# A change to a kernel

A Trainium2 kernel in Tile. Each change is traced through the code before it is run; then its result is given, and at the end why.

## The inputs

From the reference program:

~~~python
D_MODEL = 1024
BATCH = 1
SEQ = 1024
DEPTH = 1
DEC_BATCH = 8
DEC_SEQ = 8
PAST_LEN = 8192
PAGE_SIZE = 128
MIX_WIDTH = D_MODEL
W_A = MIX_WIDTH // 4
W_B = MIX_WIDTH // 4
W_C = MIX_WIDTH // 4
W_D = MIX_WIDTH - W_A - W_B - W_C
CONV_W = 4
RG_HEADS = 4
RG_HD = W_A // RG_HEADS
RG_C = 8.0
SSD_HEAD_DIM = 64
SSD_HEADS = W_B // SSD_HEAD_DIM
SSD_GROUPS = 2
SSD_STATE = 64
SSD_CHUNK = 64
SSD_BC = SSD_GROUPS * SSD_STATE
SSD_CONV_CH = W_B + 2 * SSD_BC
GDN_HEAD_DIM = 64
GDN_HEADS = W_C // GDN_HEAD_DIM
GDN_CHUNK = 64
GDN_CONV_CH = 3 * W_C
S5_GROUP = 16
S5_GROUPS = W_D // S5_GROUP
S5_STATE = 64
ALPHA = (2.0 * DEPTH) ** 0.25
BETA_OUT = (8.0 * DEPTH) ** -0.25
IN_SPLITS = (W_A, W_A,
             SSD_CONV_CH, SSD_HEADS, W_B,
             GDN_CONV_CH, GDN_HEADS, GDN_HEADS, W_C,
             W_D, W_D)
IN_COLS = sum(IN_SPLITS)
kernel_name = "hybrid_rglru_ssd_gdn_s5_step"
F32 = jnp.float32
_first_inputs = setup_inputs
_narrow_inputs = setup_inputs
~~~

The reference program's inputs, by name, type and shape:

~~~text
x_prompt: float32 [1, 1024, 1024]
x_sample: float32 [8, 8, 1024]
cache_rglru_conv: float32 [1, 8, 3, 256]
state_rglru: float32 [1, 8, 256]
cache_ssd_conv: float32 [1, 8, 3, 512]
state_ssd: float32 [1, 8, 4, 64, 64]
cache_gdn_conv: float32 [1, 8, 3, 768]
state_gdn: float32 [1, 8, 4, 64, 64]
state_s5_re: float32 [1, 8, 16, 64]
state_s5_im: float32 [1, 8, 16, 64]
w_in: float32 [1, 1024, 2828]
w_out: float32 [1, 1024, 1024]
ln_g: float32 [1, 1024]
ln_b: float32 [1, 1024]
rg_conv_w: float32 [1, 4, 256]
rg_conv_b: float32 [1, 256]
rg_gate_a_w: float32 [1, 4, 64, 64]
rg_gate_a_b: float32 [1, 256]
rg_gate_x_w: float32 [1, 4, 64, 64]
rg_gate_x_b: float32 [1, 256]
rg_lambda: float32 [1, 256]
ssd_conv_w: float32 [1, 4, 512]
ssd_conv_b: float32 [1, 512]
ssd_dt_bias: float32 [1, 4]
ssd_a_log: float32 [1, 4]
ssd_d: float32 [1, 4]
ssd_norm_w: float32 [1, 256]
gdn_conv_w: float32 [1, 4, 768]
gdn_conv_b: float32 [1, 768]
gdn_dt_bias: float32 [1, 4]
gdn_a_log: float32 [1, 4]
gdn_norm_w: float32 [1, 64]
s5_lambda_re: float32 [1, 16, 64]
s5_lambda_im: float32 [1, 16, 64]
s5_log_dt: float32 [1, 16]
s5_b_re: float32 [1, 16, 64, 16]
s5_b_im: float32 [1, 16, 64, 16]
s5_c_re: float32 [1, 16, 16, 64]
s5_c_im: float32 [1, 16, 16, 64]
s5_d: float32 [1, 256]
s5_glu_w: float32 [1, 256, 256]
s5_glu_b: float32 [1, 256]
~~~

## The kernel

This version passes the check below. Parts that the changes do not touch are left out, as marked.

~~~python
import math
from contextlib import ExitStack
import concourse.bass as bass
import concourse.tile as tile
from concourse import mybir
from concourse._compat import with_exitstack
F32 = mybir.dt.float32
F32R = mybir.dt.float32r
F16 = mybir.dt.float16
BF = mybir.dt.bfloat16
I32 = mybir.dt.int32
AF = mybir.ActivationFunctionType
OP = mybir.AluOpType
AX = mybir.AxisListType.X
PS = bass.MemoryType.PSUM
DR = bass.MemoryType.DRAM
P = 128
NP = 1024
NS = 64
T = NP + NS
CL = NP + 88
SW = CL + 3
NB = 8
ALPHA = 2.0 ** 0.25
BLOCKS = ((0, 320), (320, 704), (704, 1088))
C_AX, C_AG, C_XBC, C_DT, C_BG, C_QKV, C_BD, C_CG, C_DU, C_DG = (
# ... lines 27 to 32 left out
def hybrid_step(ctx, tc, I, O, dbg=None):
    nc = tc.nc
    mm = nc.tensor.matmul
    tr = nc.tensor.transpose
    act = nc.scalar.activation
    V = nc.vector
    G = nc.gpsimd
    tt, ts, stt = V.tensor_tensor, V.tensor_scalar, V.scalar_tensor_tensor
# ... lines 41 to 53 stand in the diff
        uid[0] += 1
        return f"{s}_{uid[0]}"
    def const(shape, dt=F32, name="c"):
        n = nm(name)
        return con.tile(shape, dt, name=n, tag=n)
    def strip(pool, dt=F32, name="s"):
        return pool.tile([P, SW], dt, name=nm(name), tag="s")
    def tmp(name="t", dt=F32):
        return bp.tile([P, 256], dt, name=nm(name), tag="t")
    def tmp2(name="u", dt=F32):
# ... lines 64 to 72 stand in the diff
    def bc(ap, n):
        return ap.unsqueeze(2).to_broadcast([ap.shape[0], ap.shape[1], n])
# ... lines 75 to 78 left out
    def load_x(i, x):
        n = NS if i == 0 else P
# ... lines 81 to 102 stand in the diff
        return his, los
# ... lines 104 to 109 left out
    xh = xp.tile([P, 8, T], F32R, name="xh", tag="xh")
    xl = xp.tile([P, 8, T], F32R, name="xl", tag="xl")
    for i in range(9):
        x, n = load_x(i, strip(cs, name="x"))
        c0 = 0 if i == 0 else NS + P * (i - 1)
        for q in range(2):
            px = bank("px")
# ... lines 117 to 170 left out
    at = [0]
# ... lines 172 to 175 left out
    for key, k in (("gdn_conv_w", 6), ("ssd_conv_w", 4)):
        add_rows(key, I[key].rearrange("j (t c) -> (j t) c", c=P), 4 * k)
    for key, k in (("gdn_conv_b", 6), ("ssd_conv_b", 4), ("rg_gate_a_b", 2), ("rg_gate_x_b", 2), ("s5_glu_b", 2)):
# ... lines 179 to 185 left out
    for key in ("rg_conv_b", "rg_lambda", "ssd_norm_w"):
# ... lines 187 to 193 left out
    def col(key, i):
        return pcol[:, rows[key] + i:rows[key] + i + 1]
    hv = const([P, 20], F32, "hv")
    for i, key in enumerate(("ssd_dt_bias", "gdn_dt_bias", "ssd_a_log", "gdn_a_log", "ssd_d")):
# ... lines 198 to 202 left out
    order = [("cache_gdn_conv", i) for i in range(6)] + [("cache_ssd_conv", i) for i in range(4)] + [
        ("cache_rglru_conv", i) for i in range(2)]
    for q in range(3):
        ct = tmp("cc")
        for j in range(4):
            key, i = order[4 * q + j]
            G.dma_start(ct[24 * j:24 * j + 24, :P], I[key].rearrange("b r (t c) -> t (b r) c", c=P)[i])
        pc = bank("pc")
        tr(pc[:, :96], ct[:96, :P], idf[:96, :96])
        V.tensor_copy(ccol[:, q], pc[:, :96])
# ... lines 213 to 228 stand in the diff
        if flip[0]:
            act(dst, src, AF.Copy)
        else:
            V.tensor_copy(dst, src)
    def gemm_strip(c0, key, i, pool):
        s = strip(pool, name="z")
        G.memset(s[:, 0:3], 0.0)
        G.tensor_copy(seqs(s[:, 1027:SW])[:, :, 0:3], cached(key, i))
        def evac(a, b, o):
            if a == 0:
                copy_out(seqs(s[:, 1027:SW])[:, :, 3:11], toks(o[:, :NS]))
# ... lines 240 to 246 stand in the diff
        act(acc[:, :CL], s[:, :CL], AF.Identity, bias=col(bkey, i), scale=col(wkey, i))
        for j in range(1, 4):
            stt(acc[:, :CL], s[:, j:j + CL], col(wkey, j * nt + i), acc[:, :CL], OP.mult, OP.add)
        return acc
    def keep_tail(s, dst):
        G.tensor_copy(dst[:, 0:3], s[:, 1024:1027])
        G.tensor_copy(dst[:, 3:27].rearrange("p (b e) -> p b e", e=3), seqs(s[:, 1027:SW])[:, :, 8:11])
    def silu_compact(s, acc):
        a0, s0 = seqs(acc[:, NP:CL])[:, :, 3:11], toks(s[:, 0:NS])
        act(s0, a0, AF.Tanh)
        act(s[:, NS:T], acc[:, :NP], AF.Tanh)
        stt(s0, s0, 1.0, a0, OP.add, OP.mult)
        stt(s[:, NS:T], s[:, NS:T], 1.0, acc[:, :NP], OP.add, OP.mult)
    def new_tails():
        return tmp("tails")[:, :162].rearrange("p (t e) -> p t e", e=27)
    def store_tails(gt, nt, oi):
        t = 0
        while t < nt:
            n = min(4, nt - t)
            pt = bank("pt")
            for j in range(n):
                tr(pt[:27, j * P:(j + 1) * P], gt[:, t + j], idf)
            o = tmp2("tl")
            copy_out(o[:27, :n * P], pt[:27, :n * P])
            nc.sync.dma_start(O[oi][0, 0, :, t * P:(t + n) * P], o[0:3, :n * P])
            nc.sync.dma_start(O[oi + 8][0].rearrange("b r c -> (b r) c")[:, t * P:(t + n) * P], o[3:27, :n * P])
            t += n
    def softplus(x, n):
        nx = small([P, n], name="nx")
# ... lines 276 to 280 left out
        ts(nx, x, 0.0, None, op0=OP.max)
# ... lines 282 to 292 left out
    def exp_fine(o, x, n):
        magic = 1.5 * 2.0 ** 23
        xc = small([P, n], name="xc")
# ... lines 296 to 322 left out
            tt(o if i == 3 else y, y, b, OP.mult)
# ... lines 324 to 330 stand in the diff
            o = ps[:, :268]
            for k in range(8):
                mm(o, xh[:, k, c0:c0 + P], whi[k], start=(k == 0), stop=False)
                mm(o, xl[:, k, c0:c0 + P], whi[k], start=False, stop=False)
                mm(o, xh[:, k, c0:c0 + P], wlo[k], start=False, stop=(k == 7))
            t = tmp("bg")
            act(t, o[:, 4:260], AF.Tanh, scale=0.5)
            stt(t, t, 1.0, o[:, 4:260], OP.add, OP.mult)
# ... lines 339 to 341 left out
    def decays(x, bias, na):
# ... lines 343 to 350 left out
        ps = bank("ac")
# ... lines 352 to 355 left out
        ac = const([P, 9, 4], F32, "ac")
        acf = ac.rearrange("p a b -> p (a b)")
        V.tensor_copy(acf, ps[:, 0:36])
        nac = const([P, 9, 4], F32, "nac")
# ... lines 360 to 366 left out
        tt(ed.rearrange("p a b -> p (a b)"), ps[:, 40:76], nacf, OP.add)
        act(ed, ed, AF.Exp)
        return dt, ac, nac, ea, el, ed
# ... lines 370 to 372 left out
    ud_d = [dr.tile([P, 8, 136], F32, name=f"dud{i}", tag=f"dud{i}") for i in range(2)]
    yd_d = [dr.tile([P, 8, 136], F32, name=f"ydd{i}", tag=f"ydd{i}") for i in range(2)]
    zd_d = [dr.tile([P, T], F32, name=f"zdd{i}", tag=f"zdd{i}") for i in range(2)]
    def s5(dp):
# ... lines 377 to 383 stand in the diff
            kw = dict(zip("abc", sh))
            for j, (u, v, op) in enumerate((((a[0], b[0]), (a[1], b[1]), OP.add if conj else OP.subtract),
                                            ((a[0], b[1]), (a[1], b[0]), OP.subtract if conj else OP.add))):
                x, y = (dt_("cm")[:, :n].rearrange(d, **kw) for _ in range(2))
# ... lines 388 to 390 left out
        pk = bank("s5p")
        for j, key in enumerate(("s5_lambda_re", "s5_lambda_im")):
# ... lines 393 to 407 left out
        for j, key in enumerate(("s5_b_re", "s5_b_im")):
# ... lines 409 to 481 left out
        sq = small([P, 2, 8], name="sq")
# ... lines 483 to 491 left out
        for j, key in enumerate(("s5_c_re", "s5_c_im")):
# ... lines 493 to 508 left out
        for j, key in enumerate(("state_s5_re", "state_s5_im")):
# ... lines 510 to 516 left out
        def sums(hf):
# ... lines 518 to 523 left out
            lg = strip(dp, name="lg")[:, :1024].rearrange("p (r q m) -> p r q m", r=2, q=4)
# ... lines 525 to 537 left out
        def lags(hf):
            tz = strip(dp, name="tz")[:, :1024].rearrange("p (g t i) -> p g t i", g=8, t=8)
            for tp in range(2):
                pt = bank("tz")
# ... lines 542 to 546 left out
        def outs(hf):
            q0 = 4 * hf
            lo = strip(dp, name="lo")[:, :1024].rearrange("p (r q t i) -> p r q t i", r=2, q=4, t=8)
# ... lines 550 to 552 left out
            for j, (u, v) in enumerate((((pa[0], ce[0]), (pa[1], ce[1])), ((pa[0], ce[2]), (pa[1], ce[0])))):
# ... lines 554 to 556 left out
                G.tensor_tensor(lo[:, j], x, y, OP.subtract)
            return lo.rearrange("p r q t i -> p r q (t i)")
        def table(hf):
            q0 = 4 * hf
            tab = strip(dp, name="tab")[:, :1024].rearrange("p (r q c) -> p r q c", r=2, q=4)
            for j in range(2):
                G.tensor_copy(tab[:, j, :, 0], u8[:, j, q0:q0 + 4])
            s = 1
            while s < P:
                cmul(tuple(tab[:, j, :, s:2 * s] for j in range(2)), tuple(tab[:, j, :, 0:s] for j in range(2)),
# ... lines 567 to 583 stand in the diff
                pv = bank("G")[:, :272].rearrange("p (r c) -> p r c", r=2)
                for r_ in range(2):
                    for g in range(2):
                        mm(pv[g * 64:(g + 1) * 64, r_], lg[:, r_, q, g * 64:(g + 1) * 64], U[:, 2 * q + g], start=True, stop=True)
                act(g_[:, :, q], pv, AF.Copy)
            gp = g_[:, :, :, 8:]
            gd = strip(dp, name="gd")[:, :1024].rearrange("p (r q c) -> p r q c", r=2, q=4)
            cmul((gd[:, 0], gd[:, 1]), tab, (gp[:, 0], gp[:, 1]), [4, P], V, G, conj=True)
            for q in range(4):
                for r_ in range(2):
                    V.tensor_tensor_scan(gd[:, r_, q], mag8[:, q0 + q:q0 + q + 1].to_broadcast([P, P]), gd[:, r_, q], 0.0, OP.mult, OP.add)
            H = strip(dp, name="H")[:, :1096].rearrange("p (r q c) -> p r q c", r=2, q=4)
            V.memset(H[:, :, :, 8:9], 0.0)
            for r_ in range(2):
                G.tensor_copy(H[:, r_, :, 0:8], hin[:, r_].rearrange("p (b q) -> p q b", q=8)[:, q0:q0 + 4])
            cmul((H[:, 0, :, 9:], H[:, 1, :, 9:]), tab, (gd[:, 0], gd[:, 1]), [4, P], V, G)
            for r_ in range(2):
                G.tensor_copy(sf[:, r_, 64 + q0:64 + q0 + 4], H[:, r_, :, 136])
            a8 = tuple(bc(pw[:, r_, 8, q0:q0 + 4], 8) for r_ in range(2))
            hs = dt_("hs")[:, :64].rearrange("p (r q b) -> p r q b", r=2, q=4)
            cmul((hs[:, 0], hs[:, 1]), a8, (H[:, 0, :, 0:8], H[:, 1, :, 0:8]), [4, 8])
            for r_ in range(2):
                tt(sf[:, r_, 0:64].rearrange("p (b q) -> p q b", q=8)[:, q0:q0 + 4], hs[:, r_], g_[:, r_, :, 0:8], OP.add)
            ys = strip(dp, name="ys")[:, :T].rearrange("p (g c) -> p g c", g=8)
            tzf = tz.rearrange("p g t i -> p g (t i)")
            ysv = ys.rearrange("p (q g) c -> p g q c", g=2)
            for q in range(0, 4, 2):
                for g2 in range(2):
                    sl = slice(g2 * 64, (g2 + 1) * 64)
                    pv = bank("y")[:, :272].rearrange("p (q c) -> p q c", q=2)
                    for j in range(2):
                        g = 2 * (q + j) + g2
                        mm(pv[:, j], tzf[:, g], U[:, g], start=True, stop=False)
                        mm(pv[:, j], lo[sl, 0, q + j], H[sl, 0, q + j, 0:136], start=False, stop=False)
                        mm(pv[:, j], lo[sl, 1, q + j], H[sl, 1, q + j, 0:136], start=False, stop=True)
                    act(ysv[:, g2, q:q + 2], pv, AF.Gelu)
            nc.sync.dma_start(yd_d[hf], ys)
            yt = strip(dp, name="yt")[:, :T].rearrange("p (t c) -> p t c", t=8)
# ... lines 622 to 640 stand in the diff
        o = tmp("sfo")
        V.tensor_copy(o[:72], pt[:72, :256])
# ... lines 643 to 647 left out
        yts = (y0, y1)
        for f in range(2):
            s = strip(dp, name="sg")
            for a, b in BLOCKS:
                pb = bank("glu")
                for k in range(2):
                    mm(pb[:, :b - a], glu[:, k, f * P:(f + 1) * P], yts[k][:, a:b], start=(k == 0), stop=(k == 1))
# ... lines 655 to 669 stand in the diff
    def h4(z):
# ... lines 671 to 677 stand in the diff
        dt, ac, nac, ea, el, ed = decays(raw[:, :, 8:12], hv[:, 4:8], nega[:, 4:8])
# ... lines 679 to 683 left out
        def norms(tiles):
            ps = bank("ssq")
            pv = ps[:, :36].rearrange("p (c h) -> p c h", h=4)
            for hp, s in enumerate(tiles):
                z = strip(cc, name="sq")
                act(z[:, :T], s[:, :T], AF.Square)
                for ti in range(9):
                    c0, n = chunk_cols(ti)
# ... lines 692 to 705 left out
        V.memset(S, 0.0)
# ... lines 707 to 713 stand in the diff
                tr(pk[:n, (2 + hp) * P:(3 + hp) * P], v[hp][:, c], idf)
            kh = r1("kh", "kh", 1)
# ... lines 716 to 743 stand in the diff
            nb = n // 64
            ah = f16("ah", "ah", 512, 2).rearrange("p (h t) -> p h t", h=4)
            al = f16("al", "ah2", 512, 2).rearrange("p (h t) -> p h t", h=4)
            V.tensor_copy(ah[:n, :, :n], A[:n, :, :n])
            G.tensor_tensor(al[:n, :, :n], A[:n, :, :n], ah[:n, :, :n], OP.subtract)
            def blocks():
                for b in range(nb):
                    yield slice(b * 64, b * 64 + 64)
# ... lines 752 to 761 stand in the diff
                t_ = pk(f16("T", "T", 256, 2))
                tt(t_[:n], pt[:n], lev[:n, l].unsqueeze(1).to_broadcast([n, 4, 64]), OP.mult)
                if l == 0:
                    mm(px[:n].rearrange("p (a t) -> p a t", t=64), idh[:n, :n], idq.to_broadcast([n, 8, 64]), start=True, stop=False, skip_group_check=True)
                pX, pY = pk(px[:, :256]), pk(px[:, 256:])
                for h in range(4):
                    for s in blocks():
                        mm(pX[s, h], idp[s] if Y is None else Y[s, h], t_[s, h], start=False, stop=False, skip_group_check=True)
# ... lines 770 to 786 stand in the diff
                    mm(pF[s, h], E[s, h], Y[s, h], start=True, stop=True)
            Yf = wk.tile([P, 4, P], F32, name=nm("Yf"), tag="py", bufs=4)
            lo, hi = slice(0, 64), slice(64, P)
            if nb == 2:
                for h in range(4):
# ... lines 792 to 801 stand in the diff
                act(x1[hi], pT_[hi], AF.Copy, scale=-1.0)
                for h in range(4):
# ... lines 804 to 809 stand in the diff
            vt, kd, Pm, Y = d["vt"], d["kd"], d["P"], d["Y"]
            first = ti == 1
            R = vt
            if not first:
                if ti == 0:
                    KS = [h4(bank("ks")[:n, :256]) for _ in range(2)]
                    ks = lambda h: KS[h % 2][:, h // 2]
                    qs = lambda h: KS[h % 2][:, 2 + h // 2]
                    S0s = strip(up, name="S0")[:, :1024].rearrange("p (z b v) -> p z b v", z=2, b=8)
# ... lines 819 to 841 left out
                R = r1("R")
                for h in range(4):
                    stt(h4(R)[:n, h], ks(h), nea[:n, ti, h:h + 1], h4(vt)[:n, h], OP.mult, OP.add)
# ... lines 845 to 855 stand in the diff
                    e = r1("elx")[:NS, :P]
# ... lines 857 to 860 left out
                    ps = bank("dS")
                    for hh in range(2):
                        h = 2 * hp + hh
                        wm = wk.tile([P, 4, P], F32, name=nm("wm"), tag="g", bufs=3).rearrange("p h t -> p (h t)").rearrange("p (b v) -> p b v", b=8)
                        tt(wm[:NS], h4(W)[:NS, h].unsqueeze(1).to_broadcast([NS, 8, 64]), bc(selq, 64), OP.mult)
                        mm(ps[hh * 64:hh * 64 + 64], kd[:NS, h * 64:(h + 1) * 64], wm[:NS].rearrange("p b v -> p (b v)"), start=True, stop=True)
                    G.tensor_tensor(S0[hp], S0[hp], bc(els, 64), OP.mult)
                    tt(S0[hp], S0[hp], ps.rearrange("p (b v) -> p b v", b=8), OP.add)
                    nc.sync.dma_start(O[15][0].rearrange("b (z hh) k v -> z (hh k) b v", hh=2)[hp], S0[hp])
            else:
                ps = bank("dS")
                for hp in range(2):
                    mm(ps[:, hp * P:(hp + 1) * P], kd[:, hp * P:(hp + 1) * P], W[:, hp * P:(hp + 1) * P], start=True, stop=True)
                for hp in range(2):
                    for hh in range(2):
# ... lines 876 to 881 stand in the diff
            o = r1("o")
            if first:
# ... lines 884 to 890 stand in the diff
            tt(m_[:n], m_[:n], rq2[:n, ti], OP.mult)
            ts(m_[:n], m_[:n], eps6, None, op0=OP.add)
# ... lines 893 to 919 stand in the diff
        drow = const([P, 4, 64], F32, "drow")
# ... lines 921 to 926 left out
        def chunk(ti):
            c0, n = chunk_cols(ti)
            c = slice(c0, c0 + n)
            px = bank("xt")
# ... lines 931 to 945 stand in the diff
                mm(pcb[g][:n, :n], BT[sl, c], CT[sl, c], start=True, stop=True)
# ... lines 947 to 952 stand in the diff
            y = r1("y")
            G.tensor_tensor(h4(y)[:n], h4(xt)[:n], drow[:n], OP.mult)
            tt(y[:n], py[:n, :256], y[:n], OP.add)
            if ti == 0:
                st = strip(up, name="st0")[:, :1024].rearrange("p (g b n) -> p g b n", g=2, b=8)
                for g in range(2):
                    nc.sync.dma_start(st[:, g], I["state_ssd"].rearrange("b (g hh) p n -> g (hh p) b n", hh=2)[g])
            if ti != 1:
# ... lines 961 to 963 left out
                else:
                    for g in range(2):
                        sl = slice(g * 64, g * 64 + 64)
                        mm(pcb[g][:, 128:256], CT[sl, c], Hs[sl].rearrange("p h d -> p (h d)"), start=True, stop=True)
# ... lines 968 to 973 stand in the diff
                pst = bank("st")
                for g in range(2):
                    sl = slice(g * 64, g * 64 + 64)
# ... lines 977 to 982 stand in the diff
            ts(s_[:n], s_[:n], 1.0 / 256, eps6, op0=OP.mult, op1=OP.add)
# ... lines 984 to 994 stand in the diff
                ph = bank("h0T")
                for bp_ in range(4):
                    tr(ph[:, bp_ * P:(bp_ + 1) * P], st[:, g, 2 * bp_:2 * bp_ + 2].rearrange("p b n -> p (b n)"), idf)
                copy_out(h0[:, g].rearrange("p z m -> p (z m)"), ph)
            selg = r1("selg").rearrange("p (g m) -> p g m", g=2)
            G.memset(selg, 0.0)
            for g in range(2):
                for b2 in range(2):
                    V.tensor_copy(selg[g * 64:(g + 1) * 64, g, b2 * 64:(b2 + 1) * 64], idf[g * 64:(g + 1) * 64, g * 64:(g + 1) * 64])
# ... lines 1004 to 1019 left out
        def sample_state(bt, xw, st):
            for g in range(2):
# ... lines 1022 to 1029 left out
                ps = bank("hs")
                mm(ps, xw[:NS, g * P:(g + 1) * P], bm[:NS].rearrange("p b n -> p (b n)"), start=True, stop=True)
                G.tensor_tensor(st[:, g], st[:, g], bc(els, 64), OP.mult)
# ... lines 1033 to 1039 stand in the diff
        V.tensor_copy(o[:, :P], pt[:, :P])
# ... lines 1041 to 1047 stand in the diff
                for hh in range(2):
                    sl = slice(hh * 64, hh * 64 + 64)
                    nc.sync.dma_start(gw[sl, j, i, sl], I[key][2 * i + hh])
# ... lines 1051 to 1056 left out
        hf = small([P, 2, 9], name="hfin")
        out = []
        for i in range(2):
            r, g = strip(up, name="r"), strip(up, name="gi")
            for j, dst in enumerate((r, g)):
                for a in range(0, CL, 384):
                    b = min(CL, a + 384)
# ... lines 1064 to 1069 stand in the diff
            act(r[:, :CL], r[:, :CL], AF.Tanh, scale=c4[:, 1, i:i + 1], bias=c4[:, 1, i:i + 1])
            q = strip(up, name="aq")
            G.tensor_tensor(q[:, :CL], a_[:, :CL], a_[:, :CL], OP.mult)
            stt(r[:, :CL], q[:, :CL], 1.0, r[:, :CL], OP.add, OP.mult)
# ... lines 1074 to 1077 left out
            V.tensor_tensor_scan(q[:, :CL], a_[:, :CL], g[:, :CL], 0.0, OP.mult, OP.add)
# ... lines 1079 to 1084 stand in the diff
        o = tmp("hfo")
        V.tensor_copy(o[:9], pt[:9, :256])
        nc.sync.dma_start(O[3][0], o[0:1])
        nc.sync.dma_start(O[11][0], o[1:9])
# ... lines 1089 to 1127 stand in the diff
        act(h_, m[:, :T], AF.Copy)
        tt(l_, m[:, :T], h_.bitcast(F32), OP.subtract)
        return h_, l_
    def gate(c0, fin_):
        g = strip(up, name="gate")
# ... lines 1133 to 1147 stand in the diff
            nc.sync.dma_start(y[:, :T], zd_d[i])
# ... lines 1149 to 1168 stand in the diff
    lnp = []
    for key in ("ln_g", "ln_b"):
        t = strip(up, name="ln")[:, :1024]
        nc.sync.dma_start(t, row(I[key]).to_broadcast([P, 1024]))
        lnp.append(t)
# ... lines 1174 to 1181 stand in the diff
            e = slice(hf * 512, hf * 512 + 512)
            c = slice(c0, c0 + P)
            for k_ in range(8):
                mm(ps, mix[k_][0][:, c], woh[:, k_, e], start=(k_ == 0), stop=False)
                mm(ps, mix[k_][0][:, c], wol[:, k_, e], start=False, stop=False)
                mm(ps, mix[k_][1][:, c], woh[:, k_, e], start=False, stop=(k_ == 7))
            stt(y[:n, e], x[:n, e], ALPHA, ps[:n], OP.mult, OP.add)
            V.bn_stats(st[:n, hf], y[:n, e])
# ... lines 1190 to 1210 left out
def kernel(**inputs):
# ... lines 1212 to 1220 left out
    for i, shape in enumerate(_OUTS):
        outs.append(nc.dram_tensor(f"out_{i}_dram", shape, F32, kind="ExternalOutput").ap())
# ... lines 1223 to 1226 left out
~~~

## The check

Each version is built for the chip and then run in the instruction-level simulator with its race detector on. The run must end, and the outputs must be finite and agree with the reference within bounds. A version can fail by a data race, a semaphore race, a deadlock, NaN or inf, wrong values, a read of memory that it has not written, or a refusal by the build. The simulator fills memory that was never written with NaN and refuses most reads of bytes that still belong to an earlier tile. Tile gives a tile its slot at its first write; tiles of one tag take their slots in the order in which the code first writes them, while other ready work may be reordered; a deadlock over slots is found when the kernel is built. The race detector takes semaphore waits and drains, with what follows from them, as order. Queue order serves between TensorE's matmuls and transposes, except in the row-tile case below; on another engine it does not order a compute instruction's write after an earlier compute instruction's read, whatever the distance. It also counts as data races, when nothing orders them, two engines on one PSUM bank and 32-partition quadrant, reads included; two matmuls from different row tiles of one tiling mode into one bank and quadrant; and two Pool instructions in which different Q7 cores both read or both write the same 16 partitions, the cores being counted from each operand's start partition. A wait on an engine's compute instruction covers its earlier compute instructions. Most reads of SBUF or PSUM bytes last written under another tensor's name are refused, padding included.

## Change 1, to the kernel above

~~~diff
--- before.py
+++ after.py
@@ -41,13 +41,13 @@
     I = {k: v[0] if k not in ("x_prompt", "x_sample") else v for k, v in I.items()}
     con = ctx.enter_context(tc.tile_pool(name="con", bufs=1))
     xp = ctx.enter_context(tc.tile_pool(name="xp", bufs=1))
-    wp = ctx.enter_context(tc.tile_pool(name="wp", bufs=2))
+    wp = ctx.enter_context(tc.tile_pool(name="wp", bufs=3))
     sm = ctx.enter_context(tc.tile_pool(name="sm", bufs=8))
     bp = ctx.enter_context(tc.tile_pool(name="bp", bufs=2))
     cs = ctx.enter_context(tc.tile_pool(name="cs", bufs=6))
     cc = ctx.enter_context(tc.tile_pool(name="cc", bufs=2))
     pg = ctx.enter_context(tc.tile_pool(name="pg", bufs=2, space=PS))
-    pm = ctx.enter_context(tc.tile_pool(name="pm", bufs=6, space=PS))
+    pm = ctx.enter_context(tc.tile_pool(name="pm", bufs=3, space=PS))
     dr = ctx.enter_context(tc.tile_pool(name="dr", bufs=1, space=DR))
     uid = [0]
     def nm(s):
@@ -64,9 +64,22 @@
         return bp.tile([P, 512], dt, name=nm(name), tag="u", bufs=1)
     def small(shape, dt=F32, name="m"):
         n = 4 * math.prod(shape[1:])
-        return sm.tile(shape, dt, name=nm(name), tag="m%d" % n, bufs={144: 6, 72: 1, 64: 4, 48: 2}.get(n, 8))
-    def bank(name="p"):
-        return pm.tile([P, 512], F32, name=nm(name), tag="m")
+        return sm.tile(shape, dt, name=nm(name), tag="m%d" % n, bufs={144: 5, 72: 1, 64: 4, 48: 2}.get(n, 8))
+    def bank(name="p", tag="b"):
+        return pm.tile([P, 512], F32, name=nm(name), tag=tag)
+    def run(g):
+        for _ in g:
+            pass
+    def merge(*streams):
+        live = [[g, 0.0, w] for g, w in streams]
+        while live:
+            e = min(live, key=lambda e: e[1] / e[2])
+            try:
+                c = next(e[0])
+                e[1] += c
+                yield c
+            except StopIteration:
+                live.remove(e)
     def dump(name, ap):
         if dbg is not None and name in dbg:
             nc.sync.dma_start(dbg[name], ap)
@@ -81,22 +94,24 @@
         nc.sync.dma_start(x[:n, :1024], xs2 if i == 0 else xp2[P * (i - 1):P * i])
         return x, n
     w_in = I["w_in"].rearrange("(k p) e -> p k e", p=P)
-    def load_w(parts):
+    def load_w(parts, kn=4, pool=None):
         n = sum(b - a for a, b in parts)
-        kn = 8 if n <= P else 4
         his, los = [], []
+        if pool is not None:
+            kp = 8 if 8 * n <= SW else 4
+            big = [[strip(pool, F32R, name=nm_)[:, :kp * n].rearrange("p (k n) -> p k n", k=kp) for _ in range(8 // kp)] for nm_ in ("wh", "wl")]
         for k0 in range(0, 8, kn):
-            wr = wp.tile([P, 1088], F32, name=nm("wr"), tag="wr", bufs=1)
+            wr = wp.tile([P, 536], F32, name=nm("wr"), tag="wr", bufs=2)
             wv = wr[:, :kn * n].rearrange("p (k n) -> p k n", k=kn)
             o = 0
             for a, b in parts:
                 nc.sync.dma_start(wv[:, :, o:o + b - a], w_in[:, k0:k0 + kn, a:b])
                 o += b - a
-            whi = wp.tile([P, 1088], F32R, name=nm("wh"), tag="wh")
-            hv_ = whi[:, :kn * n].rearrange("p (k n) -> p k n", k=kn)
+            if pool is None:
+                hv_, lv = (wp.tile([P, 536], F32R, name=nm(t), tag=t)[:, :kn * n].rearrange("p (k n) -> p k n", k=kn) for t in ("wh", "wl"))
+            else:
+                hv_, lv = (z[k0 // kp][:, k0 % kp:k0 % kp + kn] for z in big)
             act(hv_, wv, AF.Copy)
-            wlo = wp.tile([P, 1088], F32R, name=nm("wl"), tag="wl")
-            lv = wlo[:, :kn * n].rearrange("p (k n) -> p k n", k=kn)
             tt(lv, wv, hv_.bitcast(F32), OP.subtract)
             his += [hv_[:, k] for k in range(kn)]
             los += [lv[:, k] for k in range(kn)]
@@ -213,16 +228,20 @@
     def cached(key, i):
         n = order.index((key, i))
         return ccol[:, n // 4, 24 * (n % 4):24 * (n % 4) + 24].rearrange("p (b e) -> p b e", e=3)
+    def gemm_block(w, a, b, evac):
+        whi, wlo = w
+        ps = pg.tile([P, 512], F32, name=nm("pg"), tag="g")
+        o = ps[:, :b - a]
+        for k in range(8):
+            mm(o, whi[k], xh[:, k, a:b], start=(k == 0), stop=False)
+            mm(o, whi[k], xl[:, k, a:b], start=False, stop=False)
+            mm(o, wlo[k], xh[:, k, a:b], start=False, stop=(k == 7))
+        evac(a, b, o)
     def gemm_ch(c0, evac):
-        whi, wlo = load_w([(c0, c0 + P)])
+        w = load_w([(c0, c0 + P)])
         for a, b in BLOCKS:
-            ps = pg.tile([P, 512], F32, name=nm("pg"), tag="g")
-            o = ps[:, :b - a]
-            for k in range(8):
-                mm(o, whi[k], xh[:, k, a:b], start=(k == 0), stop=False)
-                mm(o, whi[k], xl[:, k, a:b], start=False, stop=False)
-                mm(o, wlo[k], xh[:, k, a:b], start=False, stop=(k == 7))
-            evac(a, b, o)
+            gemm_block(w, a, b, evac)
+            yield 3.7
     flip = [0]
     def copy_out(dst, src):
         flip[0] ^= 1
@@ -240,7 +259,7 @@
                 copy_out(s[:, 3:3 + b - NS], o[:, NS:])
             else:
                 copy_out(s[:, 3 + a - NS:3 + b - NS], o)
-        gemm_ch(c0 + P * i, evac)
+        yield from gemm_ch(c0 + P * i, evac)
         return s
     def conv(s, wkey, bkey, i, nt):
         acc = strip(cc, name="acc")
@@ -324,7 +343,7 @@
     raw = const([P, 9, 12], F32, "raw")
     bg_d = dr.tile([9, P, 256], F32, name="bgd", tag="bgd")
     def gemm_tok():
-        whi, wlo = load_w([(C_DT, C_DT + 260), (C_BD, C_BD + 8)])
+        whi, wlo = load_w([(C_DT, C_DT + 260), (C_BD, C_BD + 8)], 2, cs)
         for i in range(9):
             c0 = 0 if i == 0 else NS + P * (i - 1)
             ps = pg.tile([P, 512], F32, name=nm("pg"), tag="g")
@@ -377,7 +396,7 @@
         def dk(name):
             return dp.tile([P, 512], F32, name=nm(name), tag="k", bufs=4)
         def dt_(name):
-            return dp.tile([P, 512], F32, name=nm(name), tag="w", bufs=3)
+            return dp.tile([P, 512], F32, name=nm(name), tag="w", bufs=4)
         def cmul(o, a, b, sh, e0=V, e1=V, conj=False):
             n = math.prod(sh)
             d = {1: "p (a) -> p a", 2: "p (a b) -> p a b", 3: "p (a b c) -> p a b c"}[len(sh)]
@@ -567,17 +586,21 @@
                      tuple(tab[:, j, :, s - 1:s].to_broadcast([P, 4, s]) for j in range(2)), [4, s], G, G)
                 s *= 2
             return tab[:, 0], tab[:, 1]
-        def u_tile(i):
-            us = strip(dp, name="us")[:, :T].rearrange("p (s c) -> p s c", s=8)
-            def evac(a, b, o):
-                copy_out(us[:, :, a // 8:b // 8], o.rearrange("p (c s) -> p s c", s=8))
-            gemm_ch(C_DU + P * i, evac)
-            nc.sync.dma_start(ud_d[i], us)
-            U = strip(dp, name="U")[:, :T].rearrange("p (g c) -> p g c", g=8)
-            for s in range(8):
-                nc.sync.dma_start(U[s * 16:(s + 1) * 16], ud_d[i][:, s].rearrange("(g j) c -> j g c", j=16))
-            return U
-        def run(hf, U, lg, lo, tz, tab):
+        def u_tiles():
+            us = [strip(dp, name="us")[:, :T].rearrange("p (s c) -> p s c", s=8) for _ in range(2)]
+            ws = [load_w([(C_DU + P * i, C_DU + P * i + P)], 4, (None, dp)[i]) for i in range(2)]
+            for a, b in BLOCKS:
+                for i in range(2):
+                    gemm_block(ws[i], a, b, lambda a, b, o: copy_out(us[i][:, :, a // 8:b // 8], o.rearrange("p (c s) -> p s c", s=8)))
+            out = []
+            for i in range(2):
+                nc.sync.dma_start(ud_d[i], us[i])
+                U = strip(dp, name="U")[:, :T].rearrange("p (g c) -> p g c", g=8)
+                for s in range(8):
+                    nc.sync.dma_start(U[s * 16:(s + 1) * 16], ud_d[i][:, s].rearrange("(g j) c -> j g c", j=16))
+                out.append(U)
+            return out
+        def half_run(hf, U, lg, lo, tz, tab):
             q0 = 4 * hf
             g_ = strip(dp, name="G")[:, :T].rearrange("p (r q c) -> p r q c", r=2, q=4)
             for q in range(4):
@@ -622,19 +645,18 @@
             for g in range(8):
                 nc.sync.dma_start(yt[g * 16:(g + 1) * 16], yd_d[hf][:, g].rearrange("(t i) c -> i t c", i=16))
             return yt.rearrange("p t c -> p (t c)")
+        U0, U1 = u_tiles()
         lg0 = sums(0)
-        U0 = u_tile(0)
         lg1 = sums(1)
-        U1 = u_tile(1)
         gemm_tok()
         tab0 = table(0)
         tz0 = lags(0)
         lo0 = outs(0)
-        y0 = run(0, U0, lg0, lo0, tz0, tab0)
+        y0 = half_run(0, U0, lg0, lo0, tz0, tab0)
         tab1 = table(1)
         tz1 = lags(1)
         lo1 = outs(1)
-        y1 = run(1, U1, lg1, lo1, tz1, tab1)
+        y1 = half_run(1, U1, lg1, lo1, tz1, tab1)
         pt = bank("sf")
         for r_ in range(2):
             tr(pt[:72, r_ * P:(r_ + 1) * P], sf[:, r_], idf)
@@ -655,15 +677,15 @@
                 act(s[:, a:b], pb[:, :b - a], AF.Tanh, bias=col("s5_glu_b", f), scale=0.5)
             stt(s[:, :T], s[:, :T], 1.0, yts[f], OP.add, OP.mult)
             nc.sync.dma_start(zd_d[f], s[:, :T])
-    def gammas(wk, ti, ac, nac, heads):
+    def gammas(wk, ti, ac, nac, heads, ptag, stag, bufs):
         n = NS if ti == 0 else P
-        pr_ = bank("gam")
+        pr_ = bank("gam", ptag)
         pv = pr_[:n, :4 * n].rearrange("p (h t) -> p h t", h=4)
         neg = negs if ti == 0 else negp
         mm(pv, idb[:n, :n], neg.unsqueeze(1).to_broadcast([n, 4, n]), start=True, stop=False)
         for j, h in enumerate(heads):
             mm(pv[:, j], ac[:n, ti, h:h + 1].to_broadcast([n, n]), idf[:n, :n], start=False, stop=(j == 3), is_transpose=True)
-        g = wk.tile([P, 4, P], F32, name=nm("gam"), tag="g", bufs=3)
+        g = wk.tile([P, 4, P], F32, name=nm("gam"), tag=stag, bufs=bufs)
         for j, h in enumerate(heads):
             act(g[:n, j, :n], pv[:, j], AF.Exp, bias=nac[:n, ti, h:h + 1])
         return g
@@ -671,7 +693,7 @@
         return z.rearrange("p (h d) -> p h d", h=4)
     HO = (0, 2, 1, 3)
     def gdn(wk, up, q, k, v):
-        def r1(name, tag="r", bufs=6):
+        def r1(name, tag="r", bufs=4):
             return wk.tile([P, 256], F32, name=nm(name), tag=tag, bufs=bufs)
         def f16(name, tag, n, bufs):
             return wk.tile([P, n], F16, name=nm(name), tag=tag, bufs=bufs)
@@ -707,7 +729,7 @@
         def prep(ti):
             c0, n = chunk_cols(ti)
             c = slice(c0, c0 + n)
-            pk = bank("kt")
+            pk = bank("kt", "i")
             for hp in range(2):
                 tr(pk[:n, hp * P:(hp + 1) * P], k[hp][:, c], idf)
             for hp in range(2):
@@ -716,28 +738,33 @@
             tt(h4(kh[:n]), h4(pk[:n, :256]), bc(rk[:n, ti], 64), OP.mult)
             vt = r1("vt", "vk", 4)
             act(vt[:n], pk[:n, 256:], AF.Copy)
+            yield 0.4
             kd = r1("kd", "vk", 4)
             G.tensor_tensor(h4(kd[:n]), h4(kh[:n]), bc(ed[:n, ti], 64), OP.mult)
-            pT = bank("khT")
+            pT = bank("khT", "i")
             for hp in range(2):
                 tr(pT[:, hp * n:(hp + 1) * n], kh[:n, hp * P:(hp + 1) * P], idf[:n, :n])
             for hp in range(2):
                 copy_out(k[hp][:, c], pT[:, hp * n:(hp + 1) * n])
-            gam = gammas(wk, ti, ac, nac, HO)
+            yield 0.2
+            gam = gammas(wk, ti, ac, nac, HO, "i", "g", 3)
+            yield 0.6
             A = wk.tile([P, 4, P], F32, name=nm("A"), tag="g", bufs=3)
             Pm = wk.tile([P, 4, P], F32, name=nm("Pm"), tag="py", bufs=4)
-            pb = [bank("kq")[:n, :4 * n].rearrange("p (y z t) -> p y z t", y=2, z=2) for _ in range(2)]
+            pb = [bank("kq", "i")[:n, :4 * n].rearrange("p (y z t) -> p y z t", y=2, z=2) for _ in range(2)]
             for y, rhs in enumerate((k, q)):
                 for hp in range(2):
                     for hh in range(2):
                         sl = slice(hh * 64, hh * 64 + 64)
                         mm(pb[hh][:, y, hp], k[hp][sl, c], rhs[hp][sl, c], start=True, stop=True)
+            yield 1.7
             for hh in range(2):
                 for hp in range(2):
                     h = 2 * hp + hh
                     stt(A[:n, 2 * hh + hp, :n], pb[hh][:, 0, hp], beta[:n, ti, h:h + 1], gam[:n, 2 * hh + hp, :n], OP.mult, OP.mult)
                 tt(Pm[:n, 2 * hh:2 * hh + 2, :n], pb[hh][:, 1], gam[:n, 2 * hh:2 * hh + 2, :n], OP.mult)
             G.affine_select(A[:n, :, :n], A[:n, :, :n], pattern=[[0, 4], [1, n]], compare_op=OP.not_equal, fill=1.0, base=0, channel_multiplier=-1)
+            yield 0.1
             return dict(ti=ti, n=n, c=c, vt=vt, kd=kd, A=A, P=Pm)
         def invert(d):
             n, A = d["n"], d["A"]
@@ -752,10 +779,10 @@
             def pk(z):
                 return z.rearrange("p (h t) -> p h t", h=4)
             idq = idp[:n].unsqueeze(1)
-            px = bank("XY")
+            px = bank("XY", "i")
             X = Y = None
             for l in range(3 if n == NS else 6):
-                pt = pk(bank("T")[:, :256])
+                pt = pk(bank("T", "i")[:, :256])
                 for h in range(4):
                     for s in blocks():
                         mm(pt[s, h], ah[s, h, s], idp[s] if X is None else X[s, h], start=True, stop=True)
@@ -770,17 +797,19 @@
                 for h in range(4):
                     for s in blocks():
                         mm(pY[s, h], t_[s, h], idp[s] if Y is None else Y[s, h], start=False, stop=h == 3, skip_group_check=True)
-                XY = f16("XY", "XY", 512, 4)
+                XY = f16("XY", "XY", 512, 3)
                 act(XY[:n], px[:n], AF.Copy)
                 X, Y = pk(XY[:, :256]), pk(XY[:, 256:])
-            pe = pk(bank("E")[:, :256])
+                yield 0.7
+            pe = pk(bank("E", "i")[:, :256])
             for h in range(4):
                 for s in blocks():
                     mm(pe[s, h], ah[s, h, s], X[s, h], start=True, stop=False)
                     mm(pe[s, h], al[s, h, s], X[s, h], start=False, stop=True)
             E = pk(f16("E", "T", 256, 2))
             tt(E[:n], pe[:n], idq.to_broadcast([n, 4, 64]), OP.subtract)
-            pf = bank("F")
+            yield 0.5
+            pf = bank("F", "i")
             pF, pX1 = pk(pf[:, :256]), pk(pf[:, 256:])
             for h in range(4):
                 for s in blocks():
@@ -792,10 +821,11 @@
                     mm(pX1[lo, h], Y[lo, h], E[lo, h], start=True, stop=True)
             for s in blocks():
                 tt(Yf[s, :, s], Y[s], pF[s], OP.subtract)
+            yield 0.3
             if nb == 2:
                 x1 = pk(r1("x1", "kh2", 1))
                 tt(x1[lo], X[lo], pX1[lo], OP.subtract)
-                pj = bank("J")
+                pj = bank("J", "i")
                 pT_, pY_ = pk(pj[:, :256]), pk(pj[:, 256:])
                 for h in range(4):
                     mm(pT_[hi, h], A[lo, h, hi], x1[lo, h], start=True, stop=True)
@@ -804,6 +834,7 @@
                     mm(pY_[lo, h], x1[hi, h], Yf[hi, h, hi], start=True, stop=True)
                 act(Yf[lo, :, hi], pY_[lo], AF.Copy)
                 G.memset(Yf[hi, :, lo], 0.0)
+                yield 0.9
             d["Y"] = Yf
         def state(d):
             ti, n, c = d["ti"], d["n"], d["c"]
@@ -845,11 +876,13 @@
                 qd = r1("qd")
                 for h in range(4):
                     act(h4(qd)[:n, h], qs(h), AF.Copy, scale=ea[:n, ti, h:h + 1])
+                yield 1.0
             pw_ = bank("w")
             for h in range(4):
                 mm(pw_[:n, h * 64:(h + 1) * 64], Y[:n, HO.index(h), :n], h4(R)[:n, h], start=True, stop=True)
             W = r1("W")
             tt(h4(W)[:n], h4(pw_[:n, :256]), bc(beta[:n, ti], 64), OP.mult)
+            yield 0.8
             if ti == 0:
                 for hp in range(2):
                     pe = bank("els")
@@ -876,6 +909,7 @@
                         sl = slice(hh * 64, hh * 64 + 64)
                         h = 2 * hp + hh
                         stt(S[sl, hp, sl], S[sl, hp, sl], el[sl, ti, h:h + 1], ps[sl, hp * P + hh * 64:hp * P + hh * 64 + 64], OP.mult, OP.add)
+            yield 0.5
             po = bank("o")
             for h in range(4):
                 mm(po[:n, h * 64:(h + 1) * 64], Pm[:n, HO.index(h), :n], h4(W)[:n, h], start=True, stop=True)
@@ -884,7 +918,8 @@
                 V.tensor_copy(o[:n], po[:n, :256])
             else:
                 tt(o[:n], po[:n, :256], qd[:n], OP.add)
-            sq = r1("osq")
+            yield 0.8
+            sq = qd if not first else r1("osq")
             act(sq[:n], o[:n], AF.Square)
             m_ = small([P, 4], name="oss")
             V.tensor_reduce(m_[:n], h4(sq)[:n], AX, OP.add)
@@ -893,27 +928,37 @@
             rs = small([P, 4], name="ors")
             G.tensor_tensor(rs[:n], m_[:n], mexp[:n, :4], OP.pow)
             tt(rs[:n], rs[:n], rq8[:n, ti], OP.mult)
-            on = r1("on")
+            on = o
+            yield 0.1
             tt(h4(on)[:n], h4(o)[:n], bc(rs[:n], 64), OP.mult)
             pt = bank("oT")
             for hp in range(2):
                 tr(pt[:, hp * n:(hp + 1) * n], on[:n, hp * P:(hp + 1) * P], idf[:n, :n])
             for hp in range(2):
                 copy_out(v[hp][:, c], pt[:, hp * n:(hp + 1) * n])
-        for ti in (1, 2, 3, 4, 5, 6, 7, 8, 0):
-            d = prep(ti)
-            invert(d)
-            state(d)
+            yield 0.2
+        yield 1.0
+        ds = {}
+        def make(ti):
+            ds[ti] = yield from prep(ti)
+            yield from invert(ds[ti])
+        seq = (1, 2, 3, 4, 5, 6, 7, 8, 0)
+        yield from make(1)
+        for ti, nx in zip(seq, seq[1:] + (None,)):
+            if nx is None:
+                yield from state(ds[ti])
+            else:
+                yield from merge((state(ds[ti]), 3.5), (make(nx), 9.0))
         po = tmp("Sout")[:, :P].rearrange("p (z v) -> p z v", z=2)
         for hh in range(2):
             sl = slice(hh * 64, hh * 64 + 64)
             V.tensor_copy(po[sl], S[sl, :, sl])
         nc.sync.dma_start(O[7][0, 0].rearrange("(z hh) k v -> (hh k) z v", hh=2), po)
     def ssd(wk, up, x, BT, CT):
-        def r1(name, tag="r", bufs=6):
-            return wk.tile([P, 256], F32, name=nm(name), tag=tag, bufs=bufs)
+        def r1(name):
+            return wk.tile([P, 256], F32, name=nm(name), tag="b1", bufs=5)
         def g2(name):
-            return wk.tile([P, 4, P], F32, name=nm(name), tag="g", bufs=3)
+            return wk.tile([P, 4, P], F32, name=nm(name), tag="b2", bufs=2)
         dt, ac, nac, ea, el, ed = decays(raw[:, :, 0:4], hv[:, 0:4], nega[:, 0:4])
         wd = const([P, 9, 4], F32, "wd")
         tt(wd, ed, dt, OP.mult)
@@ -931,15 +976,17 @@
             for j in range(2):
                 tr(px[:n, j * P:(j + 1) * P], x[j][:, c], idf)
             tr(px[:n, 256:384], BT[:, c], idf)
-            xt = r1("xt", "vk", 4)
+            xt = r1("xt")
             act(xt[:n], px[:n, :256], AF.Copy)
             bt = r1("bt")
             act(bt[:n, :P], px[:n, 256:384], AF.Copy)
-            xw = r1("xw", "vk", 4)
+            xw = r1("xw")
             tt(h4(xw)[:n], h4(px[:n, :256]), bc(wd[:n, ti], 64), OP.mult)
-            bg = r1("bg", "kh", 1)
+            bg = r1("bg")
             nc.sync.dma_start(bg[:n], bg_d[ti, :n])
-            gam = gammas(wk, ti, ac, nac, (0, 1, 2, 3))
+            yield 0.3
+            gam = gammas(wk, ti, ac, nac, (0, 1, 2, 3), "b", "b2", 2)
+            yield 0.6
             pcb = [bank("cb0"), bank("cb1")]
             for g in range(2):
                 sl = slice(g * 64, g * 64 + 64)
@@ -947,6 +994,7 @@
             M = g2("M")
             for h in range(4):
                 stt(M[:n, h, :n], gam[:n, h, :n], dt[:n, ti, h:h + 1], pcb[h // 2][:n, :n], OP.mult, OP.mult)
+            yield 0.5
             py = bank("yd")
             for h in range(4):
                 mm(py[:n, h * 64:(h + 1) * 64], M[:n, h, :n], h4(xt)[:n, h], start=True, stop=True)
@@ -968,6 +1016,7 @@
                     yof = lambda h: pcb[h // 2][:, 128 + 64 * (h % 2):192 + 64 * (h % 2)]
                 for h in range(4):
                     stt(h4(y)[:n, h], yof(h), ea[:n, ti, h:h + 1], h4(y)[:n, h], OP.mult, OP.add)
+            yield 1.2
             if ti == 0:
                 sample_state(bt, xw, st)
             else:
@@ -977,6 +1026,7 @@
                     mm(pst[sl, :P], bt[:, g * 64:g * 64 + 64], xw[:, g * P:(g + 1) * P], start=True, stop=True)
                 for hh in range(2):
                     stt(Hs[:, hh], Hs[:, hh], elh[:, ti, hh:hh + 1], pst[:, hh * 64:hh * 64 + 64], OP.mult, OP.add)
+            yield 0.5
             stt(y[:n], y[:n], 0.5, bg[:n], OP.mult, OP.mult)
             s_ = small([P, 1], name="yss")
             act(bg[:n], y[:n], AF.Square, accum_out=s_[:n])
@@ -984,11 +1034,13 @@
             rs = small([P, 1], name="yrs")
             G.tensor_tensor(rs[:n], s_[:n], mexp[:n, :1], OP.pow)
             ts(y[:n], y[:n], rs[:n], None, op0=OP.mult)
+            yield 0.1
             pt = bank("yT")
             for j in range(2):
                 tr(pt[:, j * n:(j + 1) * n], y[:n, j * P:(j + 1) * P], idf[:n, :n])
             for j in range(2):
                 act(x[j][:, c], pt[:, j * n:(j + 1) * n], AF.Copy, scale=col("ssd_norm_w", j))
+            yield 0.2
         def sample_off(c, st):
             h0 = strip(up, name="h0T")[:, :1024].rearrange("p (g z m) -> p g z m", g=2, z=4)
             for g in range(2):
@@ -1033,7 +1085,7 @@
                 tt(st[:, g], st[:, g], ps.rearrange("p (b n) -> p b n", b=8), OP.add)
                 nc.sync.dma_start(O[13][0].rearrange("b (g hh) p n -> g (hh p) b n", hh=2)[g], st[:, g])
         for ti in (1, 2, 3, 4, 5, 6, 7, 8, 0):
-            chunk(ti)
+            yield from chunk(ti)
         pt = bank("hT")
         tr(pt[:, :P], Hs.rearrange("p h d -> p (h d)"), idf)
         o = tmp("ho")
@@ -1041,7 +1093,7 @@
         for g in range(2):
             nc.sync.dma_start(O[5][0, 0].rearrange("(g hh) p n -> g (hh p) n", hh=2)[g], o[:, g * 64:(g + 1) * 64])
     def rglru(wk, up, xc):
-        gw = wk.tile([P, 4, P], F32, name=nm("gw"), tag="g", bufs=3).rearrange("p (j i) m -> p j i m", j=2)
+        gw = wk.tile([P, 4, P], F32, name=nm("gw"), tag="b2", bufs=2).rearrange("p (j i) m -> p j i m", j=2)
         G.memset(gw, 0.0)
         for j, key in enumerate(("rg_gate_a_w", "rg_gate_x_w")):
             for i in range(2):
@@ -1064,6 +1116,7 @@
                     pb = bank("rg")
                     mm(pb[:, :b - a], gw[:, j, i], xc[i][:, a:b], start=True, stop=True)
                     act(dst[:, a:b], pb[:, :b - a], AF.Tanh, bias=col(("rg_gate_a_b", "rg_gate_x_b")[j], i), scale=0.5)
+                yield 2.0
             stt(g[:, :CL], g[:, :CL], 1.0, xc[i][:, :CL], OP.add, OP.mult)
             a_ = xc[i]
             act(a_[:, :CL], r[:, :CL], AF.Exp, scale=c4[:, 0, i:i + 1], bias=c4[:, 0, i:i + 1])
@@ -1079,6 +1132,7 @@
             G.tensor_copy(hf[:, i, 0:1], q[:, NP - 1:NP])
             G.tensor_copy(hf[:, i, 1:9], seqs(q[:, NP:CL])[:, :, 10])
             out.append(q)
+            yield 0.1
         pt = bank("hf")
         for i in range(2):
             tr(pt[:9, i * P:(i + 1) * P], hf[:, i], idf)
@@ -1089,39 +1143,38 @@
         return out
     with tc.tile_pool(name="dp", bufs=11, reuse_waits="tile") as dp:
         s5(dp)
+    def conv_in(c0, key, wkey, bkey, i, nt, pool, tails, silu=True):
+        s = yield from gemm_strip(c0, key, i, pool)
+        acc = conv(s, wkey, bkey, i, nt)
+        keep_tail(s, tails[:, i])
+        if silu:
+            silu_compact(s, acc)
+        return s if silu else acc
     tails = new_tails()
     z = {}
-    for i in (2, 3, 0, 1, 4, 5):
-        s = gemm_strip(C_QKV, "cache_gdn_conv", i, cs)
-        acc = conv(s, "gdn_conv_w", "gdn_conv_b", i, 6)
-        keep_tail(s, tails[:, i])
-        silu_compact(s, acc)
-        z[i] = s
-    store_tails(tails, 6, 6)
+    def in_c():
+        for i in (2, 3, 0, 1, 4, 5):
+            z[i] = yield from conv_in(C_QKV, "cache_gdn_conv", "gdn_conv_w", "gdn_conv_b", i, 6, cs, tails)
+        store_tails(tails, 6, 6)
+    run(in_c())
     q, k, v = (z[0], z[1]), (z[2], z[3]), (z[4], z[5])
     up = ctx.enter_context(tc.tile_pool(name="up", bufs=6, reuse_waits="tile"))
-    with tc.tile_pool(name="wk", bufs=1, reuse_waits="tile") as wk:
-        gdn(wk, up, q, k, v)
-        z = []
+    wk_ = tc.tile_pool(name="wk", bufs=1, reuse_waits="tile")
+    wk = wk_.__enter__()
+    zb, xc, hA = [], [], []
+    def side():
         tails = new_tails()
         for i in range(4):
-            s = gemm_strip(C_XBC, "cache_ssd_conv", i, up)
-            acc = conv(s, "ssd_conv_w", "ssd_conv_b", i, 4)
-            keep_tail(s, tails[:, i])
-            silu_compact(s, acc)
-            z.append(s)
+            zb.append((yield from conv_in(C_XBC, "cache_ssd_conv", "ssd_conv_w", "ssd_conv_b", i, 4, up, tails)))
         store_tails(tails, 4, 4)
-        ssd(wk, up, z[0:2], z[2], z[3])
-        mixB = z[0:2]
-        xc = []
         tails = new_tails()
         for i in range(2):
-            s = gemm_strip(C_AX, "cache_rglru_conv", i, up)
-            xc.append(conv(s, "rg_conv_w", "rg_conv_b", i, 2))
-            keep_tail(s, tails[:, i])
+            xc.append((yield from conv_in(C_AX, "cache_rglru_conv", "rg_conv_w", "rg_conv_b", i, 2, up, tails, silu=False)))
         store_tails(tails, 2, 2)
-        hA = rglru(wk, up, xc)
-    fin = ctx.enter_context(tc.tile_pool(name="fin", bufs=7, reuse_waits="tile"))
+    def mixers():
+        yield from ssd(wk, up, zb[0:2], zb[2], zb[3])
+        hA.extend((yield from rglru(wk, up, xc)))
+    run(merge((gdn(wk, up, q, k, v), 100.0), (side(), 66.0)))
     def split(m, pools_):
         h_ = strip(pools_[0], F32R, name="mh")[:, :T]
         l_ = strip(pools_[1], F32R, name="ml")[:, :T]
@@ -1133,15 +1186,10 @@
         def evac(a, b, o):
             act(g[:, a:b], o, AF.Tanh, scale=0.5)
             stt(g[:, a:b], g[:, a:b], 1.0, o, OP.add, OP.mult)
-        gemm_ch(c0, evac)
+        yield from gemm_ch(c0, evac)
         fin_(g)
         return g
     mix = [None] * 8
-    for i in range(2):
-        mix[2 + i] = split(mixB[i], (cs, cs))
-    for i in range(2):
-        g = gate(C_CG + P * i, lambda g: stt(g[:, :T], v[i][:, :T], col("gdn_norm_w", 0), g[:, :T], OP.mult, OP.mult))
-        mix[4 + i] = split(g, (fin, fin))
     def fin_d(i):
         def f(g):
             y = strip(up, name="yD")
@@ -1149,20 +1197,33 @@
             gv = g[:, :T].rearrange("p (c t) -> p c t", t=8)
             stt(gv, gv, 0.25, y[:, :T].rearrange("p (t c) -> p c t", t=8), OP.mult, OP.mult)
         return f
-    for i in range(2):
-        mix[6 + i] = split(gate(C_DG + P * i, fin_d(i)), ((cs, fin), (cs, fin))[i])
     def fin_a(i):
         def f(g):
             stt(toks(g[:, :NS]), toks(g[:, :NS]), 0.5, seqs(hA[i][:, NP:CL])[:, :, 3:11], OP.mult, OP.mult)
             stt(g[:, NS:T], g[:, NS:T], 0.5, hA[i][:, :NP], OP.mult, OP.mult)
         return f
+    def gates_cd():
+        for i in range(2):
+            g = yield from gate(C_CG + P * i, lambda g: stt(g[:, :T], v[i][:, :T], col("gdn_norm_w", 0), g[:, :T], OP.mult, OP.mult))
+            mix[4 + i] = split(g, (cs, cs))
+        for i in range(2):
+            g = yield from gate(C_DG + P * i, fin_d(i))
+            mix[6 + i] = split(g, ((cs, cs), (cc, cc))[i])
+    run(merge((mixers(), 40.0), (gates_cd(), 44.0)))
+    wk_.__exit__(None, None, None)
+    fin = ctx.enter_context(tc.tile_pool(name="fin", bufs=8, reuse_waits="tile"))
     for i in range(2):
-        mix[i] = split(gate(C_AG + P * i, fin_a(i)), ((fin, cc), (cc, up))[i])
+        mix[2 + i] = split(zb[i], (fin, fin))
+    def gates_a():
+        for i in range(2):
+            g = yield from gate(C_AG + P * i, fin_a(i))
+            mix[i] = split(g, (fin, fin))
+    run(gates_a())
     woh = xp.tile([P, 8, 1024], F32R, name="woh", tag="xh")
     wol = xp.tile([P, 8, 1024], F32R, name="wol", tag="xl")
     w_out = I["w_out"].rearrange("(k p) e -> p k e", p=P)
     for k_ in range(8):
-        wr = wp.tile([P, 1088], F32, name=nm("wo"), tag=("wr", "wh", "wl", "wh", "wl")[k_ % 5], bufs=1 if k_ % 5 == 0 else 2)[:, :1024]
+        wr = strip(up, name="wo")[:, :1024]
         nc.sync.dma_start(wr, w_out[:, k_])
         act(woh[:, k_], wr, AF.Copy)
         tt(wol[:, k_], wr, woh[:, k_].bitcast(F32), OP.subtract)
@@ -1174,8 +1235,8 @@
     for i in range(9):
         n = NS if i == 0 else P
         c0 = 0 if i == 0 else NS + P * (i - 1)
-        x, _ = load_x(i, wp.tile([P, 1088], F32, name=nm("x"), tag="wl"))
-        y = wp.tile([P, 1088], F32, name=nm("y"), tag="wh")
+        x, _ = load_x(i, strip(up, name="x"))
+        y = strip(up, name="y")
         st = small([P, 2, 6], name="bn")
         for hf in range(2):
             ps = pg.tile([P, 512], F32, name=nm("pg"), tag="g")
~~~

### Trace

1. The diff in order.
- Pools: `wp` bufs 2 to 3. `pm` bufs 6 to 3, with tags "b" and "i". `small` tag m144 6 to 5. `bank` gains a tag. `run` and `merge` are new.
- `load_w`: kn 4 by default, `wr` [P,536] with 2 slots, `wh`/`wl` [P,536] with 3, or strips of a given pool.
- `gemm_block` is split out; `gemm_ch`, `gemm_strip`, `gate`, `conv_in` become generators.
- s5: `gemm_tok` weights in `cs`; `u_tiles` interleaves two channel tiles; `dt_` 3 to 4; `run` renamed `half_run`.
- gdn: tag "i" for prep and invert, "r" 6 to 4, "XY" 4 to 3, `sq`/`on` alias `qd`/`o`, state and make merged.
- ssd and rglru: own tags b1 (5) and b2 (2).
- Tail: gdn merges with the projections, mixers with gates. `fin` has 8 slots and opens after `wk` closes. `wo`, `x`, `y` move to `up`.

2. PSUM space. `pg` has 2 banks, and "b" and "i" have 3 each: 2+3+3 = 8, exactly the eight banks that the Trainium skill gives per partition. It fits.

3. `load_w` sizes. Default n=128, kn=4: 512 of 536. `gemm_tok`: n=268, kn=2: 536 of 536. With 8·268=2144 > SW=1115, kp=4, so each of `wh` and `wl` takes two strips of 1072 columns: 4 of the 6 `cs` slots. Trips k0=0,2,4,6 address `z[0][:,0:2]`, `z[0][:,2:4]`, `z[1][:,0:2]`, `z[1][:,2:4]`. All eight k rows are written by `act(hv_, wv...)` and `tt(lv, ...)` before use. For `u_tiles` in `dp`, kp=8 and trips 0 and 4 fill one strip each of `wh` and `wl`, half of it per trip. A single gemm in `wp` holds two of the three `wh` slots; the next one's first half loads early and its second waits for a release that needs nothing later.

4. `u_tiles`. The lambda reads `us[i]` late, but `gemm_block` calls `evac` before i moves. Blocks 0, 320, 704, 1088 divide by 8, and the copies cover `us` columns 0:40, 40:88, 88:136. Strips: wh, wl, us0, us1, U0, U1, six printed of eleven. In `half_run(0)` the printed strips reach U0, U1, lg0, lg1, tab0, tz0, lo0, G, gd, H; `ys` follows, with tab0 and gd dead by then. Strips in left-out s5 lines are not counted.

5. "i" banks. In prep, `pk` is finished after `vt`; `pT`, `gam` and the two `pb` follow. First level of invert: px and pt; middle level the same pair; end: pe, pf, pj, each consumed in turn. Three slots suffice, and only `make` allocates them.

6. "b" banks. In `state`, each of pw_, dS, po and oT is read before its stream yields; the two KS banks are read by R and `qd` before `yield 1.0`. In a middle ssd chunk, pcb0, pcb1 and py are live: three. `pst` follows once py is read by `tt(y...)`. `pcb` stays held across `yield 0.5`, but the concurrent gates use only `pg`. `store_tails` in `side` holds one bank and yields nowhere inside. No circle appears.

7. gdn SBUF tags. "py" needs Pm and Yf for two chunks: 4 slots. "vk" holds vt and kd for two chunks: 4. "r" in a middle state: R, qd, W, o. For ti=0: R, qd, W, elx, then the second elx in R's slot, since pw_ has consumed R, and o after an elx frees. Is `sq = qd` unsafe? The Square writes `qd` after `tt(o, po, qd)`, and Tile tracks that dependency. For ti=1 `qd` is unbound, but the conditional picks `r1("osq")`. `on = o` is an aligned in-place multiply. Tiles in lines 819-841 are not visible.

8. ssd tags. b1: xt, bt, xw, bg, y fill five. `selg` comes at ti=0 after xt's last reads. b2, in the printed lines: gam and M, and later gw after they die.

9. `side` against gdn. zb takes four `up` slots, a short-lived `s` one, and S0 one: six. The xc accumulators end up in both `cc` slots, and no later `acc` in `side` needs one.

10. Does the last gate meet `cc` too early? `((cs, cs), (cc, cc))[i]` puts mix[7] where xc0 and xc1 live. Gates total 12·3.7 = 44.4 over 44 = 1.009. Mixers total 9·3.4+2·4.1 = 38.8 over 40 = 0.97. So the mixers are fully traced before that split. `cs` ends with mix[4..6] in six, `fin` with mix[0..3] in eight.

11. `up` during mixers, by hand. g_D0 is first written at gate cost 22.2 (0.50). `st0` comes after mixer cost 28.6 (0.715): zb0..3, g_D0, st0 make six. `h0T` needs a seventh, but BT (`zb[2]`) has had its last read in `mm(pcb[g]..., BT[sl, c], ...)`, so that slot frees. At gate cost 33.3 (0.757), with the mixer at 30.3 (0.7575), fin_d(0), its split and g_D1's first block are traced. rglru i=0 then holds zb0, zb1, g_D1, r0, gi0, q0: six.

12. rglru i=1: zb0, zb1, g_D1, q0 (kept in `hA`), r1, gi1 are six, and `q = strip(up, name="aq")` wants a seventh. r1 and gi1 are read after q. g_D1 needs yD, which is behind q in the tag's order. Is this a circle? The remaining exits are zb0 and zb1, whose only later readers are `mix[2 + i] = split(zb[i], (fin, fin))`. Those are later in the code but in another tag, and depend only on finished ssd data and on `fin` space over `wk`.

13. Is that `fin` space free then? The last `wk` tile printed is gw, whose matmuls feed r1 and gi1 before q. The pool is marked `reuse_waits="tile"`, so the printed lines show no tie to q. Ready work may be reordered, so the splits can run, zb0 and zb1 free two slots, and q and then yD proceed. The circle of step 12 opens, provided the scheduler looks that far ahead.

14. Final loop. lnp takes two `up` strips, x and y the other four in turn. `x[:n, :1024]` and `y[:n, e]` are written before they are read, and hA dies with gates_a.

15. Space. `wp` falls from 21760 to 17152 bytes and `dp` grows 2048. Printed `wk` tags grow by 9216−3072 = 6144, a net of about 1.4 KB there. `con` is left out, so the total cannot be formed. Users of m144 are also left out.

16. Weighing. No unordered access, unwritten read or wrong index was found; Tile places the waits. The riskiest new access is the first write of q for i=1 with `up` full. It is closed by the split of `zb[i]` into `fin`, which frees two slots. If that look-ahead failed, the build would report a deadlock. The forecast is a pass, with deadlock as the main alternative.

Verdict before the run: it passes the check (chance of passing: 57 in 100).

### Result

The version passed the check.

## Why change 1 passed

A near version deadlocked:

~~~text
DeadlockException: Deadlock detected!
Tile wh_149_609 (needed by I-611, InstActivation from kernel.py::113) is waiting for a slot of tag 'wh' of pool 'wp' (bufs=3); all of that tag's slots are held by wh_140_591, wh_143_597, wh_146_603.
Tile pg_155_717 (needed by I-718, InstMatmult from kernel.py::235) is waiting for a slot of tag 'g' of pool 'pg' (bufs=2); all of that tag's slots are held by pg_152_639, pg_154_691.
Tile z_361_1855 (needed by I-1856, InstMemset from kernel.py::253) is waiting for a slot of tag 's' of pool 'cs' (bufs=6); all of that tag's slots are held by wh_175_873, wh_176_874, wl_177_875, wl_178_876, z_339_1645, z_350_1750.
[cut]
~~~

From that version to this one:

~~~diff
--- before.py
+++ after.py
@@ -99,5 +99,6 @@
         his, los = [], []
         if pool is not None:
-            big = [[strip(pool, F32R, name=nm_)[:, :4 * n].rearrange("p (k n) -> p k n", k=4) for _ in range(2)] for nm_ in ("wh", "wl")]
+            kp = 8 if 8 * n <= SW else 4
+            big = [[strip(pool, F32R, name=nm_)[:, :kp * n].rearrange("p (k n) -> p k n", k=kp) for _ in range(8 // kp)] for nm_ in ("wh", "wl")]
         for k0 in range(0, 8, kn):
             wr = wp.tile([P, 536], F32, name=nm("wr"), tag="wr", bufs=2)
@@ -110,5 +111,5 @@
                 hv_, lv = (wp.tile([P, 536], F32R, name=nm(t), tag=t)[:, :kn * n].rearrange("p (k n) -> p k n", k=kn) for t in ("wh", "wl"))
             else:
-                hv_, lv = (z[k0 // 4][:, k0 % 4:k0 % 4 + kn] for z in big)
+                hv_, lv = (z[k0 // kp][:, k0 % kp:k0 % kp + kn] for z in big)
             act(hv_, wv, AF.Copy)
             tt(lv, wv, hv_.bitcast(F32), OP.subtract)
@@ -588,5 +589,5 @@
         def u_tiles():
             us = [strip(dp, name="us")[:, :T].rearrange("p (s c) -> p s c", s=8) for _ in range(2)]
-            ws = [load_w([(C_DU + P * i, C_DU + P * i + P)]) for i in range(2)]
+            ws = [load_w([(C_DU + P * i, C_DU + P * i + P)], 4, (None, dp)[i]) for i in range(2)]
             for a, b in BLOCKS:
                 for i in range(2):
~~~

The place most open to a deadlock is `u_tiles`: both weight sets are loaded first, then the blocks alternate between i=0 and i=1. At kn=4 one set takes two `wh` and two `wl` tiles. The line that keeps it right is `ws = [load_w([(C_DU + P * i, C_DU + P * i + P)], 4, (None, dp)[i]) for i in range(2)]`. Set 0 takes two of the three `wp` slots per tag, and set 1 goes to two `dp` strips, since `kp = 8 if 8 * n <= SW else 4` gives 8 for n=128.

The near version put both sets in `wp`: four `wh` tiles for three slots. Its message shows the circle. `wh_149_609` waits while `wh_140_591`, `wh_143_597` and `wh_146_603` are held. By the name counter, `pg_152_639` and `pg_154_691` are likely i=1's first two blocks, stuck without the fourth tile, and `pg_155_717` is i=0's last block, which needs one of those banks. Set 0's weights free only after that block. The `cs` line (`z_361_1855`) likely follows: `gemm_tok`'s four strips cannot free behind the same banks. The rule, from the message, is that a tile waits while all slots of its tag are held.

On a chip. No chip run of this version is shown, and a pass in the simulator leaves that open.

The trace in hindsight. The forecast was right, but no step counted the slots that decide the near version. Step 3 has the `dp` strips ("kp=8 and trips 0 and 4 fill one strip each") and the `wp` count of "a single gemm"; it does not add two sets, 2+2 tiles for 3 slots, against the two `pg` banks. Step 4 checks the lambda, the block columns and the strips, but not the weight slots. Steps 10 to 13 recount correctly (44.4, 38.8, 28.6, 30.3; a seventh `up` strip). Step 13 rested on a guess about look-ahead; the pass settles that no deadlock arises there, though not by which route. Steps 4, 7 and 15 leaned on left-out lines; the pass settles that the space suffices.

To carry over. When a change interleaves two matmul streams whose weights share a tag, add up the weight tiles of both against the tag's slots, and check whether the stalled stream can hold every PSUM bank that the other needs to finish and free its weights.
